# A change to a kernel

A Trainium2 kernel in Tile. Each change is traced through the code before it is run; then its result is given, and at the end why.

## The inputs

From the reference program:

~~~python
D_MODEL = 1024
BATCH = 1
SEQ = 1024
DEPTH = 2
GRID_W = 64
CTX_LEN = 256
N_MIXERS = 2
EPS = 1e-6
RET_HEADS = 4
RET_DK = 256
RET_DV = 512
RET_QK = RET_HEADS * RET_DK
RET_V = RET_HEADS * RET_DV
RET_IN = 2 * RET_QK + 2 * RET_V
RET_CHUNK = 128
ROPE_BASE = 10000.0
LRU_WIDTH = 1280
LRU_BLOCKS = 10
LRU_BW = LRU_WIDTH // LRU_BLOCKS
CONV_W = 4
LRU_C = 8.0
N_RET = (DEPTH + 1) // 2
N_LRU = DEPTH // 2
kernel_name = "hybrid_retention_rglru_prefix_dit"
_drawn_inputs = setup_inputs
def setup_inputs(seed: int = 0) -> dict:
    key = jax.random.key(seed)
    ks = jax.random.split(key, 24)
    f32 = jnp.float32
    nrm = lambda k, shape, s: jax.random.normal(k, shape, f32) * s
    x = nrm(ks[0], (BATCH, SEQ, D_MODEL), 1.0)
    c = nrm(ks[1], (BATCH, D_MODEL), 1.0)
    ctx = nrm(ks[2], (BATCH, CTX_LEN, D_MODEL), 1.0)
    c_ctx = nrm(ks[3], (D_MODEL,), 1.0)
    mod_w = nrm(ks[4], (DEPTH, D_MODEL, 3 * D_MODEL), D_MODEL ** -0.5)
    mod_b = nrm(ks[5], (DEPTH, 3 * D_MODEL), 0.02)
    norm_pre = 1.0 + nrm(ks[6], (DEPTH, D_MODEL), 0.02)
    norm_post = 1.0 + nrm(ks[7], (DEPTH, D_MODEL), 0.02)
    ret_w_in = nrm(ks[8], (N_RET, D_MODEL, RET_IN), D_MODEL ** -0.5)
    base = jnp.log1p(-(2.0 ** (-5.0 - jnp.arange(RET_HEADS, dtype=f32))))
    ret_log_decay = base * (1.0 + nrm(ks[9], (N_RET, 2, RET_HEADS), 0.1))
    ret_gn = 1.0 + nrm(ks[10], (N_RET, RET_V), 0.02)
    ret_w_out = nrm(ks[11], (N_RET, RET_V, D_MODEL), RET_V ** -0.5)
    lru_w_in = nrm(ks[12], (N_LRU, D_MODEL, 2 * LRU_WIDTH), D_MODEL ** -0.5)
    lru_conv_w = nrm(ks[13], (N_LRU, CONV_W, LRU_WIDTH), CONV_W ** -0.5)
    lru_conv_b = nrm(ks[14], (N_LRU, LRU_WIDTH), 0.01)
    lru_w_a = nrm(ks[15], (N_LRU, 2, LRU_BLOCKS, LRU_BW, LRU_BW), LRU_BW ** -0.5)
    lru_b_a = nrm(ks[16], (N_LRU, 2, LRU_WIDTH), 0.01)
    lru_w_x = nrm(ks[17], (N_LRU, 2, LRU_BLOCKS, LRU_BW, LRU_BW), LRU_BW ** -0.5)
    lru_b_x = nrm(ks[18], (N_LRU, 2, LRU_WIDTH), 0.01)
    a_pow_c = jax.random.uniform(ks[19], (N_LRU, 2, LRU_WIDTH), f32, 0.9, 0.999)
    a_base = a_pow_c ** (1.0 / LRU_C)
    lru_lambda = jnp.log(a_base) - jnp.log1p(-a_base)
    lru_w_out = nrm(ks[20], (N_LRU, LRU_WIDTH, D_MODEL), LRU_WIDTH ** -0.5)
    return {"x": x, "c": c, "ctx": ctx, "c_ctx": c_ctx,
            "mod_w": mod_w, "mod_b": mod_b, "norm_pre": norm_pre, "norm_post": norm_post,
            "ret_w_in": ret_w_in, "ret_log_decay": ret_log_decay, "ret_gn": ret_gn, "ret_w_out": ret_w_out,
            "lru_w_in": lru_w_in, "lru_conv_w": lru_conv_w, "lru_conv_b": lru_conv_b,
            "lru_w_a": lru_w_a, "lru_b_a": lru_b_a, "lru_w_x": lru_w_x, "lru_b_x": lru_b_x,
            "lru_lambda": lru_lambda, "lru_w_out": lru_w_out}
def setup_inputs(seed=0):
    import zlib
    import numpy as np
    out = dict(_drawn_inputs(seed))
    spreads = {}
    factors = {'norm_pre': 2.705,
     'norm_post': 4.145,
     'ret_gn': 15.896,
     'lru_conv_b': 5.751,
     'lru_b_a': 64.0,
     'lru_b_x': 46.96}
    for name, (base, spread) in spreads.items():
        noise = np.random.default_rng([zlib.crc32(name.encode()), seed]).standard_normal(out[name].shape)
        drawn = base * np.exp(spread * noise) if base else spread * noise
        out[name] = __import__('jax').numpy.asarray(drawn.astype(out[name].dtype))
    for name, factor in factors.items():
        out[name] = (out[name] * factor).astype(out[name].dtype)
    return out
~~~

## The kernel

This version passes the check below. Parts that the changes do not touch are left out, as marked.

~~~python
from contextlib import ExitStack
import numpy as np
import concourse.bass as bass
import concourse.tile as tile
from concourse import mybir
from concourse._compat import with_exitstack
F = mybir.dt.float32
R = mybir.dt.float32r
BF = mybir.dt.bfloat16
AF = mybir.ActivationFunctionType
ALU = mybir.AluOpType
PSUM = bass.MemoryType.PSUM
DRAM = bass.MemoryType.DRAM
P = 128
D = 1024
KT = D // P
SEQ = 1024
CTX = 256
NTOK = SEQ + CTX
H = 4
DK = 256
DV = 512
C = 256
NB = 10
EPS = 1e-6
GAP = 4
XW = SEQ + GAP + CTX
NBIG = 10
WARM = 28
C_EYE = 0
C_ONE = C_EYE + P
C_RELF = C_ONE + P
C_RELB = C_RELF + 2 * C
C_EYE2 = C_RELB + 2 * C
C_POS = C_EYE2 + 2 * C
C_END = C_POS + 9
V_C = 0
V_NP = V_C + 2 * KT
V_SH = V_NP + 2 * KT
V_SC = V_SH + 2 * KT
V_GN = V_SC + 2 * KT
V_CW = V_GN + 16
V_CB = V_CW + 4 * NB
V_BA = V_CB + NB
V_BX = V_BA + 2 * NB
V_LAM = V_BX + 2 * NB
V_END = V_LAM + 2 * NB
@with_exitstack
def hybrid_kernel(ctx: ExitStack, tc: tile.TileContext, x, cx, cst, rope, par, rows, ldec,
                  mod0, modw, wru, wro, wlx, wlg, wgt, wlo, out):
    nc = tc.nc
    V, A, G, T, S = nc.vector, nc.scalar, nc.gpsimd, nc.tensor, nc.sync
    def pool(name, stack=ctx, space=None, side="left"):
        kw = {"side": side} if space is None else {"space": space}
        return stack.enter_context(tc.tile_pool(name=name, bufs=1, reuse_waits="tile", **kw)
                                   if space is not DRAM else tc.tile_pool(name=name, bufs=1, **kw))
    def split_l(eng, lo, full, hi):
        eng.tensor_tensor(lo, full, hi.bitcast(F), ALU.subtract)
    dp = pool("dram", space=DRAM)
    per = pool("per")
    bigp = pool("big")
    def big(shape, dt, name):
        return bigp.tile(shape, dt, tag="big", name=name, bufs=NBIG)
    dq = [[dp.tile([P, 2, C], F, name=f"dq{h}_{c}") for c in range(5)] for h in range(H)]
    dk = [[dp.tile([P, 2, C], F, name=f"dk{h}_{c}") for c in range(5)] for h in range(H)]
    dkt = [[dp.tile([P, 2, DK], F, name=f"dkt{h}_{c}") for c in range(5)] for h in range(H)]
    dv = [[dp.tile([P, 2, DV], F, name=f"dv{h}_{c}") for c in range(5)] for h in range(H)]
    dg = [[dp.tile([P, 4, C], F, name=f"dg{h}_{c}") for c in range(5)] for h in range(H)]
    dmask = [dp.tile([P, 2, C], F, name=f"dmask{h}") for h in range(H)]
    dgn = [dp.tile([1, D], F, name=f"dgn{i}") for i in range(3)]
    dx1 = [dp.tile([P, D], F, name=f"dx1{t}") for t in range(8)]
    dxn = [dp.tile([P, D], F, name=f"dxn{t}") for t in range(10)]
    OGB = (0, NB - 3, NB - 1, NB)
    dog = [dp.tile([P, 8, OGB[i + 1] - OGB[i], P], F, name=f"dog{i}") for i in range(3)]
    prm = per.tile([P, V_END], F, name="prm")
    S.dma_start(prm, par)
    cmisc = per.tile([P, 2 * P], F, name="cmisc")
    S.dma_start(cmisc, cst[:, C_EYE:C_EYE + 2 * P])
    ident = cmisc[:, 0:P]
    ones = cmisc[:, P:2 * P]
    decs = per.tile([P, H, 8], F, name="decs")
    cd = per.tile([P, H, 2], F, name="cd")
    gcol = per.tile([P, 2, 2, 2, KT], F, name="gcol")
    act = per.tile([P, KT, 2], F, name="act")
    A.activation(act, prm[:, V_C:V_C + 2 * KT].rearrange("p (k w) -> p k w", w=2), AF.Silu)
    def gm(layer, which, kind):
        return gcol[:, layer, which, kind, :]
    def rms_rstd(ss):
        V.tensor_scalar(ss, ss, 1.0 / D, EPS, ALU.mult, ALU.add)
        A.activation(ss, ss, AF.Sqrt)
        V.reciprocal(ss, ss)
    GN = (512, 512, 256)
    class Tokens:
        def __init__(self, name):
            self.t = {}
            self.name = name
        def alloc(self, g, ctx_tile=big):
            for i in range(2):
                if g == 2:
                    self.t[g, i] = ctx_tile([P, KT, C], R, f"{self.name}c{i}")
                else:
                    for a in range(2):
                        self.t[g, a, i] = big([P, 4, 512], R, f"{self.name}{g}{a}{i}")
        def at(self, i, g, k, n=1):
            if g == 2:
                return self.t[g, i][:, k:k + n, :]
            return self.t[g, k // 4, i][:, k % 4:k % 4 + n, :]
        def seg(self, i, g, k, lo, n):
            return self.at(i, g, k)[:, 0, lo:lo + n]
    p1 = ExitStack()
    wp = pool("w1", p1)
    hT = Tokens("hT")
    def w1_load(h, u, raw=None, pair=None):
        if raw is None:
            raw = wp.tile([P, D], F, tag="raw", name="raw", bufs=2)
        S.dma_start(raw, wru[h, u])
        if pair is not None:
            return raw, pair[:, 0], pair[:, 1]
        wh = wp.tile([P, D], R, tag="wh", name="wh", bufs=5)
        wl = wp.tile([P, D], R, tag="wl", name="wl", bufs=5)
        return raw, wh, wl
    def w1_split(u, w, lo=0, hi=D, on=G, hi_on=A):
        raw, wh, wl = (t[:, lo:hi] for t in w)
        if u < 2:
            A.activation(wh, raw, AF.Copy, scale=DK ** -0.5)
            V.scalar_tensor_tensor(wl, raw, DK ** -0.5, wh.bitcast(F), ALU.mult, ALU.subtract)
        else:
            if hi_on is A:
                A.activation(wh, raw, AF.Copy)
            else:
                hi_on.tensor_copy(wh, raw)
            split_l(on, wl, raw, wh)
    def w1_unit(h, u):
        w = w1_load(h, u)
        w1_split(u, w)
        return w[1:]
    epa_st = ExitStack()
    epa = pool("evA", epa_st, side="right")
    cs = epa.tile([P, 2, SEQ], F, name="cs")
    st0 = ExitStack()
    sp = pool("start", st0, side="right")
    psa_st = ExitStack()
    psa = pool("ps1", psa_st, PSUM)
    def pbank(name, bufs=6):
        return psa.tile([P, 512], F, tag="pp", name=name, bufs=bufs)
    def load_x(g, alloc):
        xts = []
        for j in range(GN[g] // P):
            xt = alloc()
            S.dma_start(xt, cx[j * P:(j + 1) * P, :] if g == 2 else
                        x[g * 512 + j * P:g * 512 + (j + 1) * P, :])
            xts.append(xt)
        return xts
    def squares(xts, junk, ss, js):
        for j in js:
            A.activation(junk(), xts[j], AF.Square, accum_out=ss[:, j:j + 1])
    def norm_x(xts, ss):
        rms_rstd(ss[:, 0:len(xts)])
        for j, xt in enumerate(xts):
            if j == 3:
                A.activation(xt, xt, AF.Copy, scale=ss[:, j:j + 1])
            else:
                V.tensor_scalar(xt, xt, ss[:, j:j + 1], None, ALU.mult)
    def transpose_k(ps, xts, k):
        for j, xt in enumerate(xts):
            T.transpose(ps[:, j * P:(j + 1) * P], xt[:, k * P:(k + 1) * P], ident)
    def modulate(src, dst, g, k, on_y, on_l):
        which = int(g == 2)
        gain, shift = gm(0, which, 0)[:, k:k + 1], gm(0, which, 1)[:, k:k + 1]
        h_, l_ = hT.at(0, g, k)[:, 0, :], hT.at(1, g, k)[:, 0, :]
        A.activation(h_, src, AF.Identity, bias=shift, scale=gain)
        if on_y is A:
            A.activation(dst, src, AF.Identity, bias=shift, scale=gain)
        else:
            V.tensor_scalar(dst, src, gain, shift, ALU.mult, ALU.add)
        split_l(on_l, l_, dst, h_)
    def modulated(xts, g, bank, alloc, on_y=None):
        for k in range(KT):
            ps = bank("tr")[:, :GN[g]]
            transpose_k(ps, xts, k)
            modulate(ps, alloc()[:, :GN[g]], g, k, on_y if on_y and k % 2 else V, V if k % 2 else G)
    def sp_x():
        return sp.tile([P, D], F, tag="xt", name="xt", bufs=4)
    def sp_y():
        return sp.tile([P, 512], F, tag="y", name="y", bufs=4)
    def sp_junk():
        return sp.tile([P, D], BF, tag="y", name="junk", bufs=4)
    rstd0 = per.tile([P, 10], F, name="rstd0")
    def load_mod(k):
        mw = sp.tile([P, KT, 2 * P], F, tag="mw", name="mw", bufs=3)
        S.dma_start(mw, mod0[k])
        return mw
    def mod_mul(acc, mw):
        for kt in range(KT):
            o, a = acc[:, kt % 2, :], act[:, kt, 0:1]
            if kt < 2:
                V.tensor_scalar(o, mw[:, kt, :], a, None, ALU.mult)
            else:
                V.scalar_tensor_tensor(o, mw[:, kt, :], a, o, ALU.mult, ALU.add)
        V.tensor_tensor(acc[:, 0, :], acc[:, 0, :], acc[:, 1, :], ALU.add)
    def mod_cols(ps, acc):
        for s_ in range(2):
            T.matmul(ps[:, 2 * s_:2 * s_ + 2], acc[:, 0, s_ * P:(s_ + 1) * P], ones[:, 0:2], start=True, stop=True)
    npg = per.tile([P, KT], F, name="npg")
    V.scalar_tensor_tensor(npg, prm[:, V_SC:V_SC + KT], 1.0, prm[:, V_NP:V_NP + KT], ALU.add, ALU.mult)
    def mod_done(k, sh, gn_):
        A.activation(gm(0, 0, 0)[:, k:k + 1], gn_, AF.Identity, bias=npg[:, k:k + 1], scale=prm[:, V_NP + k:V_NP + k + 1])
        A.activation(gm(0, 0, 1)[:, k:k + 1], sh, AF.Identity, bias=prm[:, V_SH + k:V_SH + k + 1])
    hT.alloc(0)
    xT = [big([P, 4, 512], F, f"xT{a}") for a in range(2)]
    raws = [big([P, 2, D], F, f"raws{a}") for a in range(2)]
    mws = {}
    accl = {}
    def mod_step(k):
        accl[k] = sp_y().rearrange("p (a b) -> p a b", a=2)
        mod_mul(accl[k], mws.pop(k))
    def mod_close(k):
        ps = psa.tile([P, 512], F, tag=("kt", "md")[bool(k)], name="ps_c")
        mod_cols(ps, accl.pop(k))
        mod_done(k, ps[:, 0:1], ps[:, 2:3])
    def modulate0(k):
        t = xT[k // 4][:, k % 4, :]
        modulate(t, t, 0, k, A, V if k == 7 else G)
    UN0 = (0, 1, 2, 3, 8)
    def first_proj(k, us):
        for u in us:
            wh, wl = un0[u]
            for i, (w_, x_) in enumerate(((wh, 0), (wh, 1), (wl, 0))):
                T.matmul(pse[u], w_[:, k * P:(k + 1) * P], hT.at(x_, 0, k)[:, 0, :],
                         start=k == 0 and i == 0, stop=k == KT - 1 and i == 2)
    start_order = ExitStack()
    start_order.enter_context(tc.manual_schedule())
    mws[0] = load_mod(0)
    xts = load_x(0, sp_x)
    unw = [w1_load(0, u, raws[u // 2][:, u % 2]) for u in range(2)]
    mws[1] = load_mod(1)
    unw.append(w1_load(0, 2, raws[1][:, 0]))
    mws[2] = load_mod(2)
    unw.append(w1_load(0, 3, raws[1][:, 1]))
    unw.append(w1_load(0, 8))
    un0 = [w[1:] for w in unw]
    mod_step(0)
    warm = psa.tile([P, 512], F, tag="md", name="warm")
    for i in range(WARM):
        if i == WARM // 2:
            ps0 = psa.tile([P, 512], F, tag="kt", name="ps_c")
            mod_cols(ps0, accl.pop(0))
        T.matmul(warm[:, 0:2 * P], ident, cmisc, start=True, stop=True)
    squares(xts, sp_junk, rstd0, range(4))
    norm_x(xts, rstd0)
    mod_done(0, ps0[:, 0:1], ps0[:, 2:3])
    def split_a(i, **kw):
        w1_split(UN0[i], unw[i], 0, 512, **kw)
    def split_b(i, **kw):
        w1_split(UN0[i], unw[i], 512, **kw)
# ... lines 256 to 258 left out
    for k in range(6):
        trs.append(pbank("tr"))
        transpose_k(trs[k], xts, k)
        if k < 4:
            A.activation(xT[0][:, k, :], trs[k], AF.Copy)
        if k == 0:
            modulate0(0)
    split_a(2)
    for k in (4, 5):
        A.activation(xT[1][:, k - 4, :], trs[k], AF.Copy)
    mod_step(1)
    pse = [pbank("ps_a") for _ in range(3)]
# ... lines 271 to 275 left out
    split_a(3)
    split_a(4, on=V)
    for k in (6, 7):
        ps = pbank("tr")
# ... lines 280 to 322 left out
    def kdec(h, d, tt):
        return decs[:, h, 4 * d + tt:4 * d + tt + 1]
    def qdec(h, d, tt):
        return decs[:, h, 4 * d + 2 + tt:4 * d + 3 + tt]
    def g_piece(pool_, h, u, g, w, tag, bufs):
        n = GN[g]
        ps = pbank("ps_g")
        for k in range(KT):
            for i, (w_, x_) in enumerate(((0, 0), (0, 1), (1, 0))):
                T.matmul(ps[:, :n], w[w_][:, k * P:(k + 1) * P], hT.at(x_, g, k)[:, 0, :],
                         start=k == 0 and i == 0, stop=k == KT - 1 and i == 2)
        finish_g(pool_, h, u, g, ps, tag, bufs)
    def finish_g(pool_, h, u, g, ps, tag, bufs):
        n = GN[g]
        sgu = pool_.tile([P, 512], F, tag=tag, name="sgu", bufs=bufs)
        A.activation(sgu[:, :n], ps[:, :n], AF.Silu)
        if g == 2:
            S.dma_start(dg[h][0][:, u, :], sgu[:, :C])
        else:
            for j in range(2):
                S.dma_start(dg[h][1 + 2 * g + j][:, u, :], sgu[:, j * C:(j + 1) * C])
    def g_unit(pool_, h, u, groups):
        w = w1_unit(h, 8 + u)
        for g in groups:
            g_piece(pool_, h, u, g, w, "sgu", 3)
    with ExitStack() as st:
        ep = None
        def mod_vec(layer, kind, vecs):
            accs = [ep.tile([P, D], F, tag=f"acc{w}", name="acc") for w in vecs]
            for k in range(KT):
                mw = ep.tile([P, D], F, tag="mwl", name="mwl", bufs=2)
                S.dma_start(mw, modw[layer, k * P:(k + 1) * P, kind * D:(kind + 1) * D])
                for w, acc in zip(vecs, accs):
                    if k == 0:
                        V.tensor_scalar(acc, mw, act[:, k, w:w + 1], None, ALU.mult)
                    else:
                        V.scalar_tensor_tensor(acc, mw, act[:, k, w:w + 1], acc, ALU.mult, ALU.add)
            return accs
        def mod_sum(layer, kind, vecs, accs):
            for w, acc in zip(vecs, accs):
                if kind == 2:
                    dst = ep.tile([P, D], F, tag="mwl", name="dst", bufs=2)
                    S.dma_start(dst, rows[2 + layer:3 + layer, :].rearrange("o d -> (o d)").partition_broadcast(P))
                    for n in range(2):
                        ps = psa.tile([P, 512], F, tag="md", name="ps_m")
# ... lines 368 to 372 left out
                else:
                    dst = gm(layer, w, 1 - kind)
                    bias = (V_SC if kind else V_SH) + layer * KT
                    for a in range(2):
                        ps = psa.tile([P, 512], F, tag="md", name="ps_m")
# ... lines 378 to 385 left out
        def decays():
            ct = ep.tile([P, 3, 2 * C], F, tag="acc0", name="ct")
            S.dma_start(ct, cst[:, C_RELF:C_POS].rearrange("p (a b) -> p a b", a=3))
            pos = ep.tile([P, 9], F, name="pos")
            S.dma_start(pos, cst[:, C_POS:C_END])
            lg = ep.tile([P, 2 * H], F, name="lg")
            S.dma_start(lg, ldec.partition_broadcast(P))
            V.scalar_tensor_tensor(lg, lg, -1.0, lg, ALU.mult, ALU.min)
            for h in range(H):
                lf, lb = lg[:, h:h + 1], lg[:, H + h:H + h + 1]
                m = epa.tile([P, 2 * C], F, tag="rr", name="m", bufs=4)
# ... lines 397 to 405 left out
        def proj_kq(h, g, kq, un):
            n = GN[g]
            pse = [pbank("ps_a") for _ in range(2)]
            for eo in range(2):
                wh, wl = un[2 * kq + eo]
                for k in range(KT):
                    for i, (w_, x_) in enumerate(((wh, 0), (wh, 1), (wl, 0))):
                        T.matmul(pse[eo][:, :n], w_[:, k * P:(k + 1) * P], hT.at(x_, g, k)[:, 0, :],
                                 start=k == 0 and i == 0, stop=k == KT - 1 and i == 2)
            return finish_kq(h, g, kq, pse)
        def finish_kq(h, g, kq, pse):
            n = GN[g]
            dst = dq[h] if kq else dk[h]
            o2 = epa.tile([P, 2, 512], F, tag="o2", name="o2", bufs=2)
# ... lines 420 to 425 left out
            for t in range(2):
                for eo in range(2):
                    r[t, eo] = epa.tile([P, 512], F, tag="rr", name="rr", bufs=4)
# ... lines 429 to 434 left out
        def k_tokens(h, g, o2):
            for j in range(GN[g] // C):
                ps = psa.tile([P, 2, DK], F, tag="kt", name="kt")
                for tt in range(2):
                    for e in range(2):
                        o = j * C + tt * P
                        T.transpose(ps[:, tt, e * P:(e + 1) * P], o2[:, e, o:o + P], ident)
                kt = epa.tile([P, 2, DK], F, tag="ktok", name="ktok", bufs=2)
                A.activation(kt, ps, AF.Copy)
                S.dma_start(dkt[h][0 if g == 2 else 1 + 2 * g + j], kt)
        def v_stage(h, chunks):
            un = [w1_unit(h, 4 + u) for u in range(4)]
            for c in chunks:
                g, lo = (2, 0) if c == 0 else divmod((c - 1) * C, 512)
                ev = ep.tile([P, 2, DV], F, tag="ev", name="ev", bufs=2)
# ... lines 450 to 459 left out
        def kq_stage(h, groups):
            un = [w1_unit(h, u) for u in range(4)]
            for g in groups:
                o2 = proj_kq(h, g, 0, un)
                proj_kq(h, g, 1, un)
                k_tokens(h, g, o2)
# ... lines 466 to 487 left out
        def ep_s(dt=F, n=512):
            return ep.tile([P, n], dt, tag="sgu", name="y", bufs=3)
        xts = load_x(2, lambda: ep.tile([P, D], F, tag="ev", name="xt", bufs=2))
# ... lines 491 to 516 left out
    def big2(shape, dt, name):
        return b2p.tile(shape, dt, tag="big2", name=name, bufs=2)
    def raw2(name, src):
        raw = ra.tile([P, 2, C], F, tag="raw2", name=name, bufs=3)
        S.dma_start(raw, src)
        return raw
    def raw4(name):
        return ra.tile([P, D], F, tag="raw4", name=name, bufs=2)
    def load_v(h, c):
        raw = raw4("vraw").rearrange("p (a b) -> p a b", a=2)
        S.dma_start(raw, dv[h][c])
        vh = ra.tile([P, 2, DV], R, tag="vh", name="vh", bufs=2)
        vl = ra.tile([P, 2, DV], R, tag="vl", name="vl", bufs=2)
        A.activation(vh, raw, AF.Copy)
        split_l(G, vl, raw, vh)
        return vh, vl
    def split_qk(pool_, raw, nm, bufs):
        qh = pool_.tile([P, 2, C], R, tag=nm + "h", name=nm + "h", bufs=bufs)
        ql = pool_.tile([P, 2, C], R, tag=nm + "l", name=nm + "l", bufs=bufs)
        A.activation(qh, raw, AF.Copy)
        split_l(G, ql, raw, qh)
        return qh, ql
    def load_q(h, c):
        return split_qk(ra, raw2("qraw", dq[h][c]), "q", 2)
    def load_kd(h, d, c):
        raw = raw2("ktraw", dkt[h][c])
        kd = (ra if d else rc).tile([P, 2, 2, DK], R, tag="kd", name="kd")
        kh, kl = kd[:, 0], kd[:, 1]
        for tt in range(2):
            A.activation(kh[:, tt], raw[:, tt], AF.Copy, scale=kdec(h, d, tt))
            V.scalar_tensor_tensor(kl[:, tt], raw[:, tt], kdec(h, d, tt), kh[:, tt].bitcast(F),
                                   ALU.mult, ALU.subtract)
        return kh, kl
    opart, stB, stF, spB, spF = {}, {}, {}, {}, {}
    def state_half(bank, h, d, st_, e, kk, vv):
        ps = bank("g")
        n = 0
        for tt in range(2):
            for a, b in ((0, 0), (0, 1), (1, 0)):
                T.matmul(ps, kk[a][:, tt, e * P:(e + 1) * P], vv[b][:, tt, :], start=n == 0, stop=n == 5)
                n += 1
        if st_["new"]:
            V.tensor_copy(st_["t"][:, e, :], ps)
        else:
            V.scalar_tensor_tensor(st_["t"][:, e, :], st_["t"][:, e, :], cd[:, h, d:d + 1], ps, ALU.mult, ALU.add)
    def state_of(table, h):
        if h not in table:
            table[h] = {"t": big2([P, 2, DV], F, "stB") if table is stB else rc.tile([P, 2, DV], F, name="stF"),
                        "new": True}
        else:
            table[h]["new"] = False
        return table[h]
    def state_split(state, d):
        both = big2([P, 2, 2, DV], R, "sB") if d else rc.tile([P, 2, 2, DV], R, name="sF")
        sh, sl = both[:, 0], both[:, 1]
        A.activation(sh, state, AF.Copy)
        split_l(V, sl, state, sh)
        return sh, sl
    def q_state(bank, qq, ss_, qt):
        ps = bank("qs")
        n = 0
        for e in range(2):
            for a, b in ((0, 0), (0, 1), (1, 0)):
                T.matmul(ps, qq[a][:, e, qt * P:(qt + 1) * P], ss_[b][:, e, :], start=n == 0, stop=n == 5)
                n += 1
        return ps
    BC = (0, 4, 3, 2, 1)
    bq, bkv = {}, {}
    def back_load(h, i):
        c = BC[i]
        if c:
            bq[h, i] = load_q(h, c)
        if c != 1:
            bkv[h, i] = load_kd(h, 1, c), load_v(h, c)
    def back_step(bank, h, i):
        c = BC[i]
        if c:
            qq = bq.pop((h, i))
            for qt in range(2):
                ps = q_state(bank, qq, spB[h], qt)
                o = ra.tile([P, DV], F, tag="opart", name="opart", bufs=8)
# ... lines 598 to 605 left out
    def gate_pieces():
        for u in range(4):
            w = w1_unit(3, 8 + u)
            for g in range(3):
                g_piece(ra, 3, u, g, w, "raw2", 3)
                yield
# ... lines 612 to 614 left out
    def fwd_load(h, c):
        s = Step()
        s.h, s.c = h, c
        raw = raw2("kraw", dk[h][c])
        if (h, c) == (0, 0):
            kk = ra.tile([P, 2, 2, C], R, tag="kd", name="kT")
        else:
            kk = rc.tile([P, 2, 2, C], R, name="kT")
# ... lines 623 to 634 left out
        for _ in range(n):
# ... lines 636 to 648 left out
    def bank_m(name):
        return psm.tile([P, 512], F, tag="m", name=name, bufs=4)
    def bank_a(name):
        return psa2.tile([P, 512], F, tag="a", name=name, bufs=2)
    def bank_y(name):
        return psy.tile([P, 512], F, tag="y", name=name, bufs=2)
    yac, wo = {}, {}
    h2 = Tokens("h2")
    def load_wo(h, k):
        raw = raw4("woraw")
        S.dma_start(raw, wro[(4 * h + k) * P:(4 * h + k + 1) * P, :])
        w = big([P, 2, D], R, "wo")
        gn = prm[:, V_GN + 4 * h + k:V_GN + 4 * h + k + 1]
        A.activation(w[:, 0, :], raw, AF.Copy, scale=gn)
        V.scalar_tensor_tensor(w[:, 1, :], raw, gn, w[:, 0, :].bitcast(F), ALU.mult, ALU.subtract)
        wo[h, k] = w
# ... lines 665 to 667 left out
        pys = [bank_y("py") for _ in range(2)]
# ... lines 669 to 680 left out
    def finish_tile(t):
# ... lines 682 to 684 left out
        if t in (0, 2):
            gn[0] = rd.tile([P, D], F, tag="gn", name="gn")
            S.dma_start(gn[0], dgn[0 if t else 1].rearrange("o d -> (o d)").partition_broadcast(P))
        junk = rd.tile([P, D], BF, tag="t2", name="junk", bufs=4)
        ss = rd.tile([P, 2], F, tag="ssl", name="ssl", bufs=3)
        A.activation(junk, y, AF.Square, accum_out=ss[:, 0:1])
# ... lines 691 to 695 left out
        A.activation(junk, y, AF.Square, accum_out=ss[:, 1:2])
        rms_rstd(ss[:, 1:2])
        xn = ra.tile([P, D], F, tag="kd", name="xn") if t < 8 else in_v(t - 8)
        A.activation(xn, y, AF.Copy, scale=ss[:, 1:2])
# ... lines 700 to 702 left out
    gn = [None]
    def load_xn(c, alloc):
        xn = [alloc(j) for j in range(2)]
        for j in range(2):
            S.dma_start(xn[j], dxn[2 * c + j])
        return xn
    def convert(c, xn):
        which = int(c == 0)
        g, lo = (2, 0) if c == 0 else divmod((c - 1) * C, 512)
        if lo == 0:
            h2.alloc(g, big2)
        for k in range(0, KT, 2):
            ps = bank_a("xnT").rearrange("p (a b) -> p a b", a=2)
            y = rd.tile([P, 512], F, tag="t2", name="y", bufs=4).rearrange("p (a b) -> p a b", a=2)
# ... lines 717 to 726 left out
    def in_raw4(j):
        return raw4("xnl")
    def in_v(j):
        return ra.tile([P, D], F, tag=("vh", "vl")[j], name="xnl", bufs=2)
# ... lines 731 to 736 left out
    for si, (h, c) in enumerate(seq):
        s = cur
        if c == 0:
            mask = rc.tile([P, 2 * C], F, tag="mask", name="mask")
            S.dma_start(mask, dmask[h].rearrange("p a b -> p (a b)"))
        if h == 0:
            yac[c] = big([P, 2, D], F, "yac")
        if h + 1 < H:
            if c == 0:
                back_load(h + 1, 0)
        ps = bank_a("sc")
        for kt in range(2):
            n = 0
# ... lines 750 to 754 left out
        sf = rd.tile([P, 2 * C], F, tag="t2", name="sf", bufs=4)
        sh = rc.tile([P, 2 * C], R, tag="sch", name="sch")
        sl = rc.tile([P, 2 * C], R, tag="scl", name="scl")
        V.tensor_tensor(sf, ps, mask, ALU.mult)
        A.activation(sh, sf, AF.Copy)
        split_l(V, sl, sf, sh)
        sc = (sh, sl)
        if si == 0:
            back_step(bank_m, 0, 4)
        if c:
            for qt in range(2):
                pf = q_state(bank_m, s.q, spF[h], qt)
                op = opart[h, c, qt]
                V.scalar_tensor_tensor(op, pf, qdec(h, 0, qt), op, ALU.mult, ALU.add)
        if prev is not None:
            out_proj(prev, 0)
            if (h, c) == (H - 1, 4):
# ... lines 772 to 775 left out
        sg = rc.tile([P, 4, C], F, tag="sg", name="sg")
        S.dma_start(sg, dg[h][c])
        os_ = []
        for qt in range(2):
# ... lines 780 to 786 left out
            if c:
                op = opart.pop((h, c, qt))
                V.tensor_tensor(op, o, op, ALU.add)
            else:
                op = rd.tile([P, DV], F, tag="t2", name="o0", bufs=4)
                V.tensor_copy(op, o)
            os_.append(op)
            if c < 4:
                state_half(bank_m, h, 0, sF, qt, kd, s.v)
        mv = rd.tile([P, 2, 2], F, tag="mv", name="mv", bufs=3)
        for qt in range(2):
            bs = rd.tile([P, 6], F, tag="bs", name="bs", bufs=3)
            V.bn_stats(bs, os_[qt])
            V.bn_aggr(mv[:, qt], bs)
        rs = rd.tile([P, 2, 2], F, tag="rs", name="rs", bufs=3)
        V.tensor_scalar(rs[:, :, 0], mv[:, :, 1], EPS, None, ALU.add)
        A.activation(rs[:, :, 0], rs[:, :, 0], AF.Sqrt)
        V.reciprocal(rs[:, :, 0], rs[:, :, 0])
        V.scalar_tensor_tensor(rs[:, :, 1], mv[:, :, 0], -1.0, rs[:, :, 0], ALU.mult, ALU.mult)
        for qt in range(2):
            A.activation(os_[qt], os_[qt], AF.Identity, bias=rs[:, qt, 1:2], scale=rs[:, qt, 0:1])
        if c < 4:
            spF[h] = state_split(sF["t"], 0)
        if prev is not None:
            out_proj(prev, 1)
            if (h, c) == (H - 1, 2):
# ... lines 813 to 829 left out
        if (h, c) == (H - 1, 3):
            xnl[1] = load_xn(1, in_v)
            xnl[2] = load_xn(2, in_raw4)
        s.og = []
        for qt in range(2):
            pt_ = bank_a("ogT").rearrange("p (a b) -> p a b", a=4)
            for k in range(4):
                T.transpose(pt_[:, k, :], os_[qt][:, k * P:(k + 1) * P], ident)
            og = rd.tile([P, 4, P], F, tag="t2", name="og", bufs=4)
            V.tensor_tensor(og, pt_, sg[:, :, qt * P:(qt + 1) * P], ALU.mult)
            oh = rd.tile([P, 4, P], R, tag="oh", name="oh", bufs=2)
            ol = rd.tile([P, 4, P], R, tag="ol", name="ol", bufs=2)
            A.activation(oh, og, AF.Copy)
            split_l(V, ol, og, oh)
            s.og.append((oh, ol))
        prev = s
    p2l.close()
    wst = ExitStack()
    wp2 = pool("w3", wst)
    wraws = None
    def unit(src, tag, w=D, bufs=3, dst=None, on=G, raw=None):
        dst = dst or wp2
        if raw is None:
            raw = wraws.tile([P, w], F, tag="raw", name="raw", bufs=2)
        S.dma_start(raw, src)
        wh = dst.tile([P, w], R, tag=tag + "h", name="wh", bufs=bufs)
        wl = dst.tile([P, w], R, tag=tag + "l", name="wl", bufs=bufs)
        A.activation(wh, raw, AF.Copy)
        split_l(on, wl, raw, wh)
        return wh, wl
    wxs = {}
    xrps = [big([P, XW + 3], F, f"xrp{i}") for i in range(2)]
    for t_ in xrps:
        V.memset(t_[:, 0:2], 0.0)
        V.memset(t_[:, 2 + SEQ:2 + SEQ + GAP], 0.0)
        V.memset(t_[:, XW + 2:XW + 3], 0.0)
    GO = (0, 512, SEQ)
    XO = (2, 2 + 512, 2 + SEQ + GAP)
    def proj(w, g):
        ps = bank_a("pj")
        for k in range(KT):
            for i, (w_, x_) in enumerate(((0, 0), (0, 1), (1, 0))):
                T.matmul(ps[:, :GN[g]], w[w_][:, k * P:(k + 1) * P], h2.at(x_, g, k)[:, 0, :],
                         start=k == 0 and i == 0, stop=k == KT - 1 and i == 2)
        return ps
    def project_x(b, g):
        if b not in wxs:
            wxs[b] = unit(wlx[b], "wx")
        ps = proj(wxs[b], g)
        A.activation(xrps[b % 2][:, XO[g]:XO[g] + GN[g]], ps[:, :GN[g]], AF.Copy)
    wxs[0] = unit(wlx[0], "wx", on=V, raw=in_v(0))
    wxs[1] = unit(wlx[1], "wx", raw=in_v(1))
    for qt in range(2):
        out_proj(prev, qt)
    p2s.close()
    px_st = ExitStack()
    px = pool("ps_g", px_st, PSUM)
    xnl[3] = load_xn(3, in_v)
    xn4 = [finish_tile(8 + j) for j in range(2)]
    for b in range(2):
        for g in (2, 0):
            project_x(b, g)
    convert(3, xnl[3])
    convert(4, xn4)
    p2.close()
    wraws = pool("w3raw", wst)
    lst = ExitStack()
    lp = pool("lru", lst, side="right")
    spc = lp.tile([P, 2, 2 * NB], F, name="spc")
    sm_ = lp.tile([P, 4, 2 * NB], F, name="spl")
    lam = prm[:, V_LAM:V_LAM + 2 * NB]
    e, s, z, r = (sm_[:, i, :] for i in range(4))
    V.scalar_tensor_tensor(e, lam, -1.0, lam, ALU.mult, ALU.max)
    A.activation(e, e, AF.Exp, scale=-1.0)
# ... lines 904 to 916 left out
    def wt(nm):
        return lp.tile([P, NTOK], F, tag="wt", name=nm, bufs=10)
    def stage_x(b, done=()):
        xrp = xrps[b % 2]
        for g in (2, 0, 1):
            if g not in done:
                project_x(b, g)
        xc = wt("xc")
        def cw(j):
            return prm[:, V_CW + 4 * b + j:V_CW + 4 * b + j + 1]
        for o, i, n in ((SEQ, SEQ + GAP, CTX), (0, 0, SEQ)):
            V.tensor_scalar(xc[:, o:o + n], xrp[:, i + 2:i + 2 + n], cw(2), prm[:, V_CB + b:V_CB + b + 1],
                            ALU.mult, ALU.add)
            for j in (0, 1, 3):
                V.scalar_tensor_tensor(xc[:, o:o + n], xrp[:, i + j:i + j + n], cw(j), xc[:, o:o + n],
                                       ALU.mult, ALU.add)
        xh = lp.tile([P, NTOK], R, tag="xch", name="xch")
        xl = lp.tile([P, NTOK], R, tag="xcl", name="xcl")
        A.activation(xh, xc, AF.Copy)
        split_l(V, xl, xc, xh)
        return xc, (xh, xl)
    def stage_g(b):
        w = unit(wlg[b], "wx")
        gs = lp.tile([P, SEQ], F, tag="gs", name="gs", bufs=3)
        for g in range(2):
            ps = proj(w, g)
            o = gs[:, g * 512:(g + 1) * 512]
            A.activation(o, ps, AF.Sigmoid)
            V.tensor_tensor(o, ps, o, ALU.mult)
        return gs
    def stage_r1(b, xc, xx):
        wg = wgs.pop(b)
        gates = []
        for q in range(4):
            pg = px.tile([P, 1536], F, tag="gt", name="gt", bufs=2)
            for g in range(3):
                for i, (w_, x_) in enumerate(((0, 0), (0, 1), (1, 0))):
                    T.matmul(pg[:, GO[g]:GO[g] + GN[g]], wg[w_][:, q * P:(q + 1) * P],
                             xx[x_][:, GO[g]:GO[g] + GN[g]], start=i == 0, stop=i == 2)
            d, isx = divmod(q, 2)
            bcol = (V_BX if isx else V_BA) + d * NB + b
            s = wt(f"gate{q}")
            A.activation(s, pg[:, 0:NTOK], AF.Sigmoid, bias=prm[:, bcol:bcol + 1])
            gates.append(s)
        ats, qds = [], []
        for d in range(2):
            r = gates[2 * d]
            at = wt("a")
            col = d * NB + b
            A.activation(at, r, AF.Exp, scale=spc[:, 1, col:col + 1])
            A.activation(r, r, AF.Tanh, scale=spc[:, 0, col:col + 1])
            ats.append(at)
        for d in range(2):
            r, gi = gates[2 * d], gates[2 * d + 1]
            qd = wt("qd")
            G.tensor_tensor(qd, ats[d], ats[d], ALU.mult)
            V.scalar_tensor_tensor(qd, qd, 1.0, r, ALU.add, ALU.mult)
            G.tensor_tensor(gi, gi, xc, ALU.mult)
            qds.append(qd)
        return ats, qds, (gates[1], gates[3])
    def stage_r2(b, ats, qds, gis, gs):
        for d in range(2):
            A.activation(qds[d], qds[d], AF.Sqrt)
        hs = []
        for d in range(2):
            at, qd, hh = ats[d], qds[d], gis[d]
            V.tensor_tensor(qd, qd, hh, ALU.mult)
            def dr(a, lo, hi):
                return a[:, lo:hi][:, ::-1] if d else a[:, lo:hi]
            V.tensor_tensor_scan(dr(hh, SEQ, NTOK), dr(at, SEQ, NTOK), dr(qd, SEQ, NTOK), 0.0, ALU.mult, ALU.add)
            last = hh[:, SEQ:SEQ + 1] if d else hh[:, NTOK - 1:NTOK]
            V.tensor_tensor_scan(dr(hh, 0, SEQ), dr(at, 0, SEQ), dr(qd, 0, SEQ), last, ALU.mult, ALU.add)
            hs.append(hh)
        hsum = hs[0][:, 0:SEQ]
        V.tensor_tensor(hsum, hsum, hs[1][:, 0:SEQ], ALU.add)
        G.tensor_tensor(gs, gs, hsum, ALU.mult)
        i = int(b >= OGB[1]) + int(b >= OGB[2])
        G.dma_start(dog[i][:, :, b - OGB[i], :], gs.rearrange("p (t c) -> p t c", c=P))
    x_, r_, g_, wgs = {}, {}, {}, {}
    def load_wg(b):
        wgs[b] = unit(wgt[b], "wg", 4 * P, 1, lp)
    load_wg(0)
    for b in range(NB):
        x_[b] = stage_x(b, (2, 0) if b < 2 else ())
        if b >= 2:
            stage_r2(b - 2, *r_.pop(b - 2), g_.pop(b - 2))
        g_[b] = stage_g(b)
        if b:
            r_[b - 1] = stage_r1(b - 1, *x_.pop(b - 1))
            load_wg(b)
    wst.close()
    wl_ = []
    def load_wl(k):
        raw = op_.tile([P, D], F, tag="raw", name="raw", bufs=2)
        S.dma_start(raw, wlo[k * P:(k + 1) * P, :])
        w = big([P, 2, D], R, "wl")
        A.activation(w[:, 0, :], raw, AF.Copy)
        split_l(G if k % 2 else V, w[:, 1, :], raw, w[:, 0, :])
        wl_.append(w)
    ogs = {}
    def load_og(t, part):
        lo, hi = OGB[part], OGB[part + 1]
        n = hi - lo
        if part == 0:
            both = big2([P, 2, n, P], R, "ogA") if t != 2 else op_.tile([P, 2, n, P], R, name="ogA")
        else:
            both = op_.tile([P, 2, n, P], R, tag="ogB", name="ogB", bufs=6)
        og = op_.tile([P, n, P], F, tag="ograw" if part == 0 else "ogrB", name="og", bufs=2 if part else 1)
        S.dma_start(og, dog[part][:, t])
        A.activation(both[:, 0], og, AF.Copy)
        split_l(V, both[:, 1], og, both[:, 0])
        for k in range(lo, hi):
            ogs[t, k] = both[:, 0, k - lo, :], both[:, 1, k - lo, :]
    def mm4(py, t, k):
        for i, (o_, w_) in enumerate(((0, 0), (0, 1), (1, 0))):
            for n in range(2):
                T.matmul(py[n], ogs[t, k][o_], wl_[k][:, w_, n * 512:(n + 1) * 512],
                         start=k == 0 and i == 0, stop=k == NB - 1 and i == 2)
    fp = None
    def finish(t, py):
        xr = fp.tile([P, D], F, tag="xr", name="xr", bufs=2)
        S.dma_start(xr, dx1[t])
        ss = fp.tile([P, 2], F, tag="ss", name="ss", bufs=2)
        for n in range(2):
            junk = fp.tile([P, 512], BF, tag="junk", name="junk", bufs=2)
            A.activation(junk, py[n], AF.Square, accum_out=ss[:, n:n + 1])
        V.tensor_tensor(ss[:, 0:1], ss[:, 0:1], ss[:, 1:2], ALU.add)
        rms_rstd(ss[:, 0:1])
        z = fp.tile([P, D], F, tag="z", name="z", bufs=2)
        for n in range(2):
            zn = z[:, n * 512:(n + 1) * 512]
            V.scalar_tensor_tensor(zn, py[n], ss[:, 0:1], gn1[:, n * 512:(n + 1) * 512], ALU.mult, ALU.mult)
            V.tensor_tensor(zn, zn, xr[:, n * 512:(n + 1) * 512], ALU.add)
        S.dma_start(out[0, t * P:(t + 1) * P, :], z)
    def bank_p():
        py = py4.tile([P, 2, 512], F, tag="py", name="py", bufs=3)
        return [py[:, n, :] for n in range(2)]
    op_ = pool("o4", p3)
    py_st = ExitStack()
    K1 = OGB[1]
    load_og(0, 0)
    pys = [[bank_a("py") for _ in range(2)]]
    for k in range(3):
        load_wl(k)
        mm4(pys[0], 0, k)
    r_[NB - 1] = stage_r1(NB - 1, *x_.pop(NB - 1))
    for k in range(3, K1):
        load_wl(k)
        mm4(pys[0], 0, k)
    px_st.close()
    py4 = pool("ps4", py_st, PSUM)
    for t in (1, 2):
        load_og(t, 0)
    stage_r2(NB - 2, *r_.pop(NB - 2), g_.pop(NB - 2))
    pys += [bank_p() for _ in range(2)]
    for t in (1, 2):
        for k in range(K1):
            mm4(pys[t], t, k)
    load_wl(K1)
    stage_r2(NB - 1, *r_.pop(NB - 1), g_.pop(NB - 1))
    lst.close()
    for k in range(K1 + 1, NB):
        load_wl(k)
    for part in (1, 2):
        for t in range(3):
            load_og(t, part)
            for k in range(OGB[part], OGB[part + 1]):
                mm4(pys[t], t, k)
    fp = pool("fin", p3, side="right")
    gn1 = fp.tile([P, D], F, name="gn1")
    S.dma_start(gn1, dgn[2].rearrange("o d -> (o d)").partition_broadcast(P))
    for t in range(3):
        finish(t, pys[t])
    for t in range(3, 8):
        for part in range(3):
            load_og(t, part)
        py = [bank_a("py") for _ in range(2)] if t % 4 == 0 else bank_p()
        for k in range(NB):
            mm4(py, t, k)
        finish(t, py)
    py_st.close()
    pa_st.close()
    p3.close()
def _tables():
    cst = np.zeros((P, C_END), np.float32)
# ... lines 1102 to 1118 left out
    inv = np.float32(10000.0) ** (-np.arange(n_freq, dtype=np.float32) / np.float32(n_freq))
    row = np.repeat(np.arange(SEQ // grid_w, dtype=np.float32), grid_w)
    col = np.tile(np.arange(grid_w, dtype=np.float32), SEQ // grid_w)
    ang = np.concatenate([row[:, None] * inv, col[:, None] * inv], axis=-1).astype(np.float32)
    rope = np.stack([np.cos(ang.astype(np.float64)).T, np.sin(ang.astype(np.float64)).T], axis=1)
    return cst, np.ascontiguousarray(rope.astype(np.float32))
def _cols(v):
    return np.asarray(v).reshape(-1, P).T
def kernel(**inputs):
# ... lines 1128 to 1132 left out
    par = np.concatenate([
        np.stack([_cols(a["c"][0]), _cols(a["c_ctx"])], axis=2).reshape(P, 2 * KT),
        _cols(a["norm_pre"]), _cols(mb[:, 0]), _cols(mb[:, 1]), _cols(a["ret_gn"][0]),
        a["lru_conv_w"][0].reshape(4, NB, P).transpose(2, 1, 0).reshape(P, 4 * NB),
        _cols(a["lru_conv_b"][0]), _cols(a["lru_b_a"][0]), _cols(a["lru_b_x"][0]), _cols(a["lru_lambda"][0]),
    ], axis=1)
# ... lines 1139 to 1151 left out
    mod0 = a["mod_w"][0][:, :2 * D].reshape(KT, P, 2, KT, P).transpose(3, 1, 0, 2, 4).reshape(KT, P, KT, 2 * P)
    wl = a["lru_w_in"][0].reshape(KT, P, 2, NB, P).transpose(2, 3, 1, 0, 4).reshape(2, NB, P, D)
    wa, wx = a["lru_w_a"][0], a["lru_w_x"][0]
    wgt = np.stack([wa[0], wx[0], wa[1], wx[1]], axis=2).reshape(NB, P, 4 * P)
    arrays = {
        "x": a["x"][0], "ctx": a["ctx"][0], "cst": cst, "rope": rope, "par": par, "rows": rows,
# ... lines 1158 to 1162 left out
    for name, v in arrays.items():
        v = np.ascontiguousarray(v)
        ins[f"in_{name}"] = v
        args.append(nc.dram_tensor(f"in_{name}", v.shape, mybir.dt.from_np(v.dtype), kind="ExternalInput").ap())
    args.append(nc.dram_tensor("out_0", (1, SEQ, D), F, kind="ExternalOutput").ap())
# ... lines 1168 to 1172 left out
~~~

## The check

Each version is built for the chip and then run in the instruction-level simulator with its race detector on. The run must end, and the outputs must be finite and agree with the reference within bounds. A version can fail by a data race, a semaphore race, a deadlock, NaN or inf, wrong values, a read of memory that it has not written, or a refusal by the build. The simulator fills memory that was never written with NaN and refuses most reads of bytes that still belong to an earlier tile. Tile gives a tile its slot at its first write; tiles of one tag take their slots in the order in which the code first writes them, while other ready work may be reordered; a deadlock over slots is found when the kernel is built.

## Change 1, to the kernel above

~~~diff
--- before.py
+++ after.py
@@ -70,8 +70,7 @@
     dgn = [dp.tile([1, D], F, name=f"dgn{i}") for i in range(3)]
     dx1 = [dp.tile([P, D], F, name=f"dx1{t}") for t in range(8)]
     dxn = [dp.tile([P, D], F, name=f"dxn{t}") for t in range(10)]
-    OGB = (0, NB - 3, NB - 1, NB)
-    dog = [dp.tile([P, 8, OGB[i + 1] - OGB[i], P], F, name=f"dog{i}") for i in range(3)]
+    dog = dp.tile([P, 8, NB - 2, P], F, name="dog")
     prm = per.tile([P, V_END], F, name="prm")
     S.dma_start(prm, par)
     cmisc = per.tile([P, 2 * P], F, name="cmisc")
@@ -944,42 +943,45 @@
             A.activation(o, ps, AF.Sigmoid)
             V.tensor_tensor(o, ps, o, ALU.mult)
         return gs
-    def stage_r1(b, xc, xx):
-        wg = wgs.pop(b)
-        gates = []
-        for q in range(4):
-            pg = px.tile([P, 1536], F, tag="gt", name="gt", bufs=2)
-            for g in range(3):
-                for i, (w_, x_) in enumerate(((0, 0), (0, 1), (1, 0))):
-                    T.matmul(pg[:, GO[g]:GO[g] + GN[g]], wg[w_][:, q * P:(q + 1) * P],
-                             xx[x_][:, GO[g]:GO[g] + GN[g]], start=i == 0, stop=i == 2)
-            d, isx = divmod(q, 2)
-            bcol = (V_BX if isx else V_BA) + d * NB + b
-            s = wt(f"gate{q}")
-            A.activation(s, pg[:, 0:NTOK], AF.Sigmoid, bias=prm[:, bcol:bcol + 1])
-            gates.append(s)
-        ats, qds = [], []
+    def gate(b, q, wg, xx, alloc=wt):
+        pg = px.tile([P, 1536], F, tag="gt", name="gt", bufs=2)
+        for g in range(3):
+            for i, (w_, x_) in enumerate(((0, 0), (0, 1), (1, 0))):
+                T.matmul(pg[:, GO[g]:GO[g] + GN[g]], wg[w_][:, q * P:(q + 1) * P],
+                         xx[x_][:, GO[g]:GO[g] + GN[g]], start=i == 0, stop=i == 2)
+        d, isx = divmod(q, 2)
+        bcol = (V_BX if isx else V_BA) + d * NB + b
+        s = alloc(f"gate{q}")
+        A.activation(s, pg[:, 0:NTOK], AF.Sigmoid, bias=prm[:, bcol:bcol + 1])
+        return s
+    def decay(b, gates, allocs=(wt, wt)):
+        ats = []
         for d in range(2):
             r = gates[2 * d]
-            at = wt("a")
+            at = allocs[d]("a")
             col = d * NB + b
             A.activation(at, r, AF.Exp, scale=spc[:, 1, col:col + 1])
             A.activation(r, r, AF.Tanh, scale=spc[:, 0, col:col + 1])
             ats.append(at)
+        return ats
+    def weigh(d, ats, gates):
+        r, qd = gates[2 * d], wt("qd")
+        G.tensor_tensor(qd, ats[d], ats[d], ALU.mult)
+        V.scalar_tensor_tensor(r, qd, 1.0, r, ALU.add, ALU.mult)
+    def stage_r1(b, xc, xx):
+        wg = wgs.pop(b)
+        gates = [gate(b, q, wg, xx) for q in range(4)]
+        ats = decay(b, gates)
         for d in range(2):
-            r, gi = gates[2 * d], gates[2 * d + 1]
-            qd = wt("qd")
-            G.tensor_tensor(qd, ats[d], ats[d], ALU.mult)
-            V.scalar_tensor_tensor(qd, qd, 1.0, r, ALU.add, ALU.mult)
-            G.tensor_tensor(gi, gi, xc, ALU.mult)
-            qds.append(qd)
-        return ats, qds, (gates[1], gates[3])
-    def stage_r2(b, ats, qds, gis, gs):
+            weigh(d, ats, gates)
+            G.tensor_tensor(gates[2 * d + 1], gates[2 * d + 1], xc, ALU.mult)
+        return ats, gates
+    def stage_r2(b, ats, gates, gs, on=G):
         for d in range(2):
-            A.activation(qds[d], qds[d], AF.Sqrt)
+            A.activation(gates[2 * d], gates[2 * d], AF.Sqrt)
         hs = []
         for d in range(2):
-            at, qd, hh = ats[d], qds[d], gis[d]
+            at, qd, hh = ats[d], gates[2 * d], gates[2 * d + 1]
             V.tensor_tensor(qd, qd, hh, ALU.mult)
             def dr(a, lo, hi):
                 return a[:, lo:hi][:, ::-1] if d else a[:, lo:hi]
@@ -989,44 +991,49 @@
             hs.append(hh)
         hsum = hs[0][:, 0:SEQ]
         V.tensor_tensor(hsum, hsum, hs[1][:, 0:SEQ], ALU.add)
-        G.tensor_tensor(gs, gs, hsum, ALU.mult)
-        i = int(b >= OGB[1]) + int(b >= OGB[2])
-        G.dma_start(dog[i][:, :, b - OGB[i], :], gs.rearrange("p (t c) -> p t c", c=P))
+        on.tensor_tensor(gs, gs, hsum, ALU.mult)
+    def store_g(b, gs):
+        G.dma_start(dog[:, :, b, :], gs.rearrange("p (t c) -> p t c", c=P))
     x_, r_, g_, wgs = {}, {}, {}, {}
     def load_wg(b):
         wgs[b] = unit(wgt[b], "wg", 4 * P, 1, lp)
     load_wg(0)
-    for b in range(NB):
+    for b in range(NB - 1):
         x_[b] = stage_x(b, (2, 0) if b < 2 else ())
         if b >= 2:
-            stage_r2(b - 2, *r_.pop(b - 2), g_.pop(b - 2))
+            stage_r2(b - 2, *r_.pop(b - 2), g_[b - 2])
+            store_g(b - 2, g_.pop(b - 2))
         g_[b] = stage_g(b)
         if b:
             r_[b - 1] = stage_r1(b - 1, *x_.pop(b - 1))
             load_wg(b)
-    wst.close()
-    wl_ = []
-    def load_wl(k):
+    wl_ = {}
+    def load_wl(k, hi=A, lo=G):
         raw = op_.tile([P, D], F, tag="raw", name="raw", bufs=2)
         S.dma_start(raw, wlo[k * P:(k + 1) * P, :])
         w = big([P, 2, D], R, "wl")
-        A.activation(w[:, 0, :], raw, AF.Copy)
-        split_l(G if k % 2 else V, w[:, 1, :], raw, w[:, 0, :])
-        wl_.append(w)
+        if hi is A:
+            A.activation(w[:, 0, :], raw, AF.Copy)
+        else:
+            hi.tensor_copy(w[:, 0, :], raw)
+        split_l(lo, w[:, 1, :], raw, w[:, 0, :])
+        wl_[k] = w
     ogs = {}
-    def load_og(t, part):
-        lo, hi = OGB[part], OGB[part + 1]
-        n = hi - lo
-        if part == 0:
-            both = big2([P, 2, n, P], R, "ogA") if t != 2 else op_.tile([P, 2, n, P], R, name="ogA")
-        else:
-            both = op_.tile([P, 2, n, P], R, tag="ogB", name="ogB", bufs=6)
-        og = op_.tile([P, n, P], F, tag="ograw" if part == 0 else "ogrB", name="og", bufs=2 if part else 1)
-        S.dma_start(og, dog[part][:, t])
+    def load_og(t):
+        n = NB - 2
+        both = big2([P, 2, n, P], R, "ogA")
+        og = op_.tile([P, n, P], F, tag="ograw", name="og", bufs=1)
+        S.dma_start(og, dog[:, t])
         A.activation(both[:, 0], og, AF.Copy)
         split_l(V, both[:, 1], og, both[:, 0])
-        for k in range(lo, hi):
-            ogs[t, k] = both[:, 0, k - lo, :], both[:, 1, k - lo, :]
+        for k in range(n):
+            ogs[t, k] = both[:, 0, k, :], both[:, 1, k, :]
+    def split_g(b, gs):
+        both = [op_.tile([P, SEQ], R, tag="og89", name="og89", bufs=4) for _ in range(2)]
+        A.activation(both[0], gs, AF.Copy)
+        split_l(V, both[1], gs, both[0])
+        for t in range(8):
+            ogs[t, b] = tuple(o[:, t * P:(t + 1) * P] for o in both)
     def mm4(py, t, k):
         for i, (o_, w_) in enumerate(((0, 0), (0, 1), (1, 0))):
             for n in range(2):
@@ -1051,46 +1058,77 @@
     def bank_p():
         py = py4.tile([P, 2, 512], F, tag="py", name="py", bufs=3)
         return [py[:, n, :] for n in range(2)]
+    tail = ExitStack()
+    tail.enter_context(tc.manual_schedule())
+    py_st = ExitStack()
+    stage_r2(NB - 3, *r_.pop(NB - 3), g_[NB - 3])
+    store_g(NB - 3, g_.pop(NB - 3))
+    for g in (2, 0, 1):
+        project_x(NB - 1, g)
+    gs9 = stage_g(NB - 1)
+    wg, (xc8, xx) = wgs.pop(NB - 2), x_.pop(NB - 2)
+    gates8 = [gate(NB - 2, q, wg, xx) for q in range(2)]
+    G.tensor_tensor(gates8[1], gates8[1], xc8, ALU.mult)
+    xc9, xx9 = stage_x(NB - 1, (0, 1, 2))
+    gates8 += [gate(NB - 2, q, wg, xx) for q in range(2, 4)]
+    load_wg(NB - 1)
+    G.tensor_tensor(gates8[3], gates8[3], xc8, ALU.mult)
+    wst.close()
     op_ = pool("o4", p3)
-    py_st = ExitStack()
-    K1 = OGB[1]
-    load_og(0, 0)
+    load_og(0)
+    load_wl(0, A, V)
+    load_wl(1, A, V)
+    ats8 = decay(NB - 2, gates8)
+    wg = wgs.pop(NB - 1)
+    def wt_big(nm):
+        return big([P, NTOK], F, nm)
+    K1 = NB - 3
+    gates9 = [gate(NB - 1, q, wg, xx9) for q in range(2)]
     pys = [[bank_a("py") for _ in range(2)]]
-    for k in range(3):
-        load_wl(k)
+    for k in range(2):
         mm4(pys[0], 0, k)
-    r_[NB - 1] = stage_r1(NB - 1, *x_.pop(NB - 1))
-    for k in range(3, K1):
-        load_wl(k)
-        mm4(pys[0], 0, k)
+    for d in range(2):
+        weigh(d, ats8, gates8)
+    G.tensor_tensor(gates9[1], gates9[1], xc9, ALU.mult)
+    load_wl(2, A, V)
+    mm4(pys[0], 0, 2)
+    gates9 += [gate(NB - 1, q, wg, xx9, wt_big) for q in range(2, 4)]
+    G.tensor_tensor(gates9[3], gates9[3], xc9, ALU.mult)
     px_st.close()
     py4 = pool("ps4", py_st, PSUM)
-    for t in (1, 2):
-        load_og(t, 0)
-    stage_r2(NB - 2, *r_.pop(NB - 2), g_.pop(NB - 2))
-    pys += [bank_p() for _ in range(2)]
-    for t in (1, 2):
+    load_wl(3, A, V)
+    mm4(pys[0], 0, 3)
+    ats9 = decay(NB - 1, gates9, (wt_big, wt))
+    for k in range(4, K1):
+        load_wl(k, A, V)
+        mm4(pys[0], 0, k)
+    load_og(1)
+    stage_r2(NB - 2, ats8, gates8, g_[NB - 2], V)
+    for d in range(2):
+        weigh(d, ats9, gates9)
+    split_g(NB - 2, g_[NB - 2])
+    for t in range(1, 4):
+        if t > 1:
+            load_og(t)
+        pys.append(bank_p())
         for k in range(K1):
             mm4(pys[t], t, k)
-    load_wl(K1)
-    stage_r2(NB - 1, *r_.pop(NB - 1), g_.pop(NB - 1))
+    stage_r2(NB - 1, ats9, gates9, gs9, V)
+    split_g(NB - 1, gs9)
     lst.close()
-    for k in range(K1 + 1, NB):
-        load_wl(k)
-    for part in (1, 2):
-        for t in range(3):
-            load_og(t, part)
-            for k in range(OGB[part], OGB[part + 1]):
-                mm4(pys[t], t, k)
+    for k in range(K1, NB):
+        load_wl(k, A, G)
+        for t in range(4):
+            mm4(pys[t], t, k)
+    tail.close()
     fp = pool("fin", p3, side="right")
     gn1 = fp.tile([P, D], F, name="gn1")
     S.dma_start(gn1, dgn[2].rearrange("o d -> (o d)").partition_broadcast(P))
-    for t in range(3):
+    for t in range(4):
         finish(t, pys[t])
-    for t in range(3, 8):
-        for part in range(3):
-            load_og(t, part)
-        py = [bank_a("py") for _ in range(2)] if t % 4 == 0 else bank_p()
+    for t in range(4, 8):
+        load_og(t)
+        py = bank_p() if t % 4 else [bank_a("py") for _ in range(2)]
         for k in range(NB):
             mm4(py, t, k)
         finish(t, py)
~~~

### Trace

1. The diff in order.
- `dog`: three DRAM tiles become one, `[P, 8, NB - 2, P]`, holding blocks 0 to 7.
- `stage_r1` is split into `gate`, `decay` and `weigh`. `qd` becomes a temporary and the product goes into `r`. Tag `wt` has 10 slots.
- `stage_r2` works on `gates` in place, and its last multiply is on `on`. `store_g` takes over the DMA.
- The main loop now ends at `NB - 1`, so block 9 is left for the tail. `wl_` becomes a dict.
- `load_og(t)` always takes `big2(..., "ogA")` with n = 8. `split_g` puts blocks 8 and 9 into `og89` (4 slots).
- A tail under `tc.manual_schedule()` covers gates8, gates9, `wt_big` (tag `big`), K1 = 7, four row tiles t = 0 to 3, and PSUM `gt`, `a`, `py`.
- The last output loop covers t = 4 to 7.

2. `dog` indices. `store_g(b, ...)` runs for b = 0 to 6 in the loop (b - 2 with b up to 8) and for b = 7 in the tail. That is 8 columns, 0 to 7, matching `NB - 2`. Every column is stored before `load_og(0)` in code order, so each read has a writer.

3. `weigh`: `G.tensor_tensor(qd, ats[d], ats[d], ALU.mult)`, then `V.scalar_tensor_tensor(r, qd, 1.0, r, ALU.add, ALU.mult)`. This is (a² + 1)·tanh, the same value as before, now held in `gates[2d]`. `stage_r2` takes the square root of that tile, and `hh` is `gates[2d+1]`. The operands are fp32 SBUF tiles and the in-place form is elementwise. The values are unchanged.

4. `wt` slots in the tail, 10 available. After `stage_r2(7)`, xc8 is live. With four gates8 and xc9 the count is 6. xc8 is released after the multiply of gates8[3], leaving 5. ats8 brings it to 7 and gates9[0..1] to 9. The first `qd` is the tenth tile, and it is released by its V reader before the second one is written. xc9 is released after gates9[3], leaving 8. ats9[1] makes 9. A `qd` of block 9 comes after block 8 is consumed. The tag fits.

5. `big` slots, 10 available. The old holders are 8 h2 tiles (groups 0 and 1) and 2 `xrps`. The h2 tiles end at `stage_g(NB - 1)` and `xrps` at `stage_x(NB - 1, ...)`, both before `load_wl(0, A, V)`. New tiles in order of first write are wl0, wl1, wl2, gate2, gate3, wl3, a, wl4, wl5, wl6: ten. wl7, wl8 and wl9 then need gate2, gate3 and a, whose last reads are in `stage_r2(NB - 1, ...)`, which is written before `load_wl(7)`. That tag closes, provided any free slot may be taken, and the earlier use of `big` by the long-lived `yac` beside a stream of `wo` tiles already depends on that.

6. PSUM. `gt` holds 2 × 3 banks and `a` holds 2. `px_st.close()` follows the last gate, then `py` takes 3 × 2 banks. pys[0] holds both `a` banks and pys[1..3] the three `py` tiles, so all 8 banks are used with no fourth `py` requested before `finish(1, ...)`. Accumulation starts at k == 0 and ends at k == NB - 1 for each t, in its own banks, as the PSUM page of the Trainium skill wants.

7. `xch`/`xcl` have one slot each, since the pool has bufs=1. `stage_x(NB - 1, (0, 1, 2))` writes the tiles of block 9, and the gates8 calls for q = 2, 3 that read those of block 8 are written after it. Is this a cycle between engines? The matmuls of q = 2 and 3 need `gt` slots freed by the sigmoids of q = 0 and 1, which precede the `xh` activation on the scalar engine. PE can therefore run q = 2 and 3 while the scalar engine holds at `xh`, then release it. With each engine kept in its own order there is no cycle. A builder demanding that the release already be emitted would stop here, but no printed line settles that. The loop itself has the same order outside a manual schedule.

8. `big2` has 2 slots: `b2p.tile(shape, dt, tag="big2", name=name, bufs=2)`. The previous holders are the two h2 tiles of group 2, last read by `project_x(NB - 1, 2)`. `load_og(0)` takes one slot and `load_og(1)` the other. In the old code t = 2 had its own tile in `op_`; now it asks for a third `big2` tile. What frees ogA(0)?

9. The readers of ogA(0) are `ogs[0, k]` for k = 0 to 7, because n = NB - 2 = 8. Before `load_og(2)` the code runs mm4(pys[0], 0, k) for k = 0, 1, then 2, then 3, then `range(4, K1)` = 4, 5, 6, with `K1 = NB - 3` = 7. Column 7 is not among them. Its reader is in `for k in range(K1, NB): load_wl(k, A, G); for t in range(4): mm4(pys[t], t, k)`, first trip k = 7, t = 0. The same holds for ogA(1): `for k in range(K1)` stops at 6, and its column 7 is read in that same final loop.

10. Trips of the loop `for t in range(1, 4)`. At t = 1 there is no load, and mm4 runs for k = 0 to 6. At t = 2, `load_og(2)` has `A.activation(both[:, 0], og, AF.Copy)` as its first write, needing a `big2` slot. Both slots are held, each until an mm4 with k = 7. PE's next instructions in code order are mm4(pys[2], 2, 0..6), which read ogA(2). mm4(pys[0], 0, 7) stands behind them and behind those of t = 3. So the scalar engine waits for PE to pass k = 7, while PE waits for the scalar engine to write ogA(2). The weight is blocked as well: wl7's `A.activation` stands behind that same scalar write.

11. Could reordering break the ring? If ready work could overtake, `stage_r2(NB - 1)`, `split_g`, `load_wl(7)` and mm4 with k = 7 for t = 0, 1 could run before `load_og(2)`. But `tail.enter_context(tc.manual_schedule())` encloses all of this up to `tail.close()` after the final loop, so the written order holds on PE and on the scalar engine. The ring stays, and it does not depend on timing.

12. Remaining places. `og89` needs 2 + 2 tiles and has 4 slots. `gs` has three live at most. `wg` has one slot, and `load_wg(NB - 1)` follows the last gates8 matmul. The `op_` pool holds 8 + 4 + 16 = 28 KiB, less than its former 32.5 KiB. In the last loop `load_og(4)` onward comes after the readers of the earlier tiles, so two slots suffice there.

13. Weighing: values, indices, PSUM and the other tags hold as far as the printed lines go. The two `big2` slots do not, because four ogA tiles are needed while the column-7 readers of the first two come after the third tile's first use. The forecast is a deadlock over slots, found when the kernel is built. The remaining doubt is how strictly the manual schedule keeps written order.

Verdict before the run: it deadlocks (chance of passing: 6 in 100).

### Result

The version deadlocked.

~~~text
DeadlockException: Deadlock detected!
Tile og_13050 (needed by I-13051, InstDMACopy from kernel.py::1026) is waiting for a slot of tag 'ograw' of pool 'o4' (bufs=1); all of that tag's slots are held by og_13002.
Tile ogA_13001 (needed by I-13004, InstActivation from kernel.py::1027) is waiting for a slot of tag 'big2' of pool 'big2' (bufs=2); all of that tag's slots are held by ogA_12777, ogA_12933.
If the tiles on a line above must be live at the same time, raise bufs= for their tag or give some of them another tag.
  line 1206, in kernel: with tile.TileContext(nc) as tc:
~~~

## Trying a fix

Steps 8 to 11 found this: `ogA_13001` is the tile of `load_og(2)`, its two `big2` holders those of t = 0 and 1, and `og_13050` queues behind `og_13002`. Column 7 must be multiplied first, so wl7 needs a `big` slot, taken from gate 2.

~~~diff
--- before.py
+++ after.py
@@ -1083,5 +1083,5 @@
     def wt_big(nm):
         return big([P, NTOK], F, nm)
-    K1 = NB - 3
+    K1 = NB - 2
     gates9 = [gate(NB - 1, q, wg, xx9) for q in range(2)]
     pys = [[bank_a("py") for _ in range(2)]]
@@ -1093,5 +1093,5 @@
     load_wl(2, A, V)
     mm4(pys[0], 0, 2)
-    gates9 += [gate(NB - 1, q, wg, xx9, wt_big) for q in range(2, 4)]
+    gates9 += [gate(NB - 1, q, wg, xx9, alloc) for q, alloc in ((2, wt), (3, wt_big))]
     G.tensor_tensor(gates9[3], gates9[3], xc9, ALU.mult)
     px_st.close()
~~~

Each ogA tile now has its last reader before the second next load. `big` holds wl0 to wl7, gate 3 and one `a`: ten, and wl8 and wl9 follow those two. `wt` reaches ten at gate 2, drops to nine when `xc9` ends, and is ten again with `ats9[1]`; block 9's `qd` follows block 8's release. No space is added. The risk is a slot held longer than counted, or a hidden race. Chance of passing: 83 in 100.

The patched version passed the check.

The pass confirms the pair of edits together; neither was tested alone, and the patched version was not run on a chip. It cures the slot cycle and keeps the four row tiles. Given up is an overlap: gate 2 now takes the tenth `wt` slot, so it waits for a `qd` tile to be released. The try's "must be multiplied first" is too strong: a separate tile for column 7 would also free the slot.

## Why change 1 failed

A slot comes back only after the last use of its whole tile, and inside a `tc.manual_schedule()` without `engines=`, as here, a reader written, on its own engine, behind an instruction that needs the tile asking for the slot cannot come forward. The message names the tiles that wait and the holders of the slots; the order of the readers comes from the code.

Before the change t = 2 had its own tile in `op_`, and part 0 ended at `OGB[1]`, the same bound as `K1`, so no column was left for later.

On a chip. The build stops while the instructions are being ordered, so no program exists and nothing reaches a chip.

The trace in hindsight. Steps 8 to 11 decided it, and they hold. Step 11 took the manual schedule to keep the written order; the result agrees. Step 7's doubt over `xch` is settled by the pass, since the patched version leaves that order alone. Step 5's proviso about `yac` leaned on the left-out `out_proj`; in the patched version wl8 and wl9 take the `big` slots of gate 3 and `a`, and the check passes. There step 4's `wt` count is ten at gate 2 and again at `ats9[1]`.

To carry over. When a change widens a tile to more blocks and splits its consumers at a separate constant, check that every block is read before the tag runs out of slots, or that the blocks read later have a tile or a slot of their own. Then recount each tag whose tiles are pulled earlier by moving that split.
